# A change to a kernel

A Trainium2 kernel in raw Bass. Each change is traced through the code before it is run; then its result is given, and at the end why.

## The inputs

From the reference program:

~~~python
D_MODEL = 1024
BATCH = 1
SEQ = 256
DEPTH = 2
DEC_BATCH = 8
DEC_SEQ = 4
PAST_LEN = 1024
PAGE_SIZE = 128
HEAD_DIM = 64
N_HEADS = D_MODEL // HEAD_DIM
H_SB = N_HEADS // 2
H_MOBA = N_HEADS - H_SB
MOBA_BLOCK = 256
MOBA_TOPK = 3
NSA_HQ = N_HEADS
NSA_HKV = 4
NSA_GROUP = NSA_HQ // NSA_HKV
CMP_BLOCK = 32
CMP_STRIDE = 16
CMP_HIDDEN = 256
SLC_BLOCK = 64
SLC_TOPK = 16
WINDOW = 512
D_FF = ((8 * D_MODEL + 3 * 256 - 1) // (3 * 256)) * 256
ROPE_THETA = 10000.0
NORM_EPS = 1e-6
SB_QBLOCK = 128
GATHER_QBLOCK = 16
N_EVEN = (DEPTH + 1) // 2
N_ODD = DEPTH // 2
EVEN_IN = 3 * N_HEADS * HEAD_DIM
ODD_IN = NSA_HQ * HEAD_DIM + 6 * NSA_HKV * HEAD_DIM + 3 * NSA_HQ
NEG_BIG = -1e30
FORCE_SCORE = 1e9
kernel_name = 'hybrid_stickbreak_moba_nsa_step'
_drawn_inputs = setup_inputs
def setup_inputs(seed: int = 0) -> dict:
    key = jax.random.key(seed)
    ks = jax.random.split(key, 24)
    n_pages = PAST_LEN // PAGE_SIZE
    n_pool = (5 * DEC_BATCH * n_pages + 3) // 4
    win_eff = min(WINDOW, PAST_LEN)
    f32 = jnp.float32
    def nrm(k, shape, scale=1.0):
        return jax.random.normal(k, shape, f32) * scale
    def gain(k, shape):
        return 1.0 + 0.02 * jax.random.normal(k, shape, f32)
    page_table = jax.random.permutation(ks[0], n_pool)[:DEC_BATCH * n_pages].reshape(DEC_BATCH, n_pages).astype(jnp.int32)
    return {
        'x_prompt': nrm(ks[1], (BATCH, SEQ, D_MODEL)),
        'x_sample': nrm(ks[2], (DEC_BATCH, DEC_SEQ, D_MODEL)),
        'cache_kv0': nrm(ks[3], (N_EVEN, n_pool, PAGE_SIZE, 2, N_HEADS, HEAD_DIM)),
        'cache_kv1': nrm(ks[4], (N_ODD, n_pool, PAGE_SIZE, 4, NSA_HKV, HEAD_DIM)),
        'state_win': nrm(ks[5], (N_ODD, DEC_BATCH, win_eff, 2, NSA_HKV, HEAD_DIM)),
        'page_table': page_table,
        'g_mix0': gain(ks[6], (N_EVEN, D_MODEL)),
        'w_in0': nrm(ks[7], (N_EVEN, D_MODEL, EVEN_IN), D_MODEL ** -0.5),
        'g_q0': gain(ks[8], (N_EVEN, HEAD_DIM)),
        'g_k0': gain(ks[9], (N_EVEN, HEAD_DIM)),
        'w_out0': nrm(ks[10], (N_EVEN, N_HEADS * HEAD_DIM, D_MODEL), (N_HEADS * HEAD_DIM) ** -0.5),
        'g_mix1': gain(ks[11], (N_ODD, D_MODEL)),
        'w_in1': nrm(ks[12], (N_ODD, D_MODEL, ODD_IN), D_MODEL ** -0.5),
        'g_q1': gain(ks[13], (N_ODD, HEAD_DIM)),
        'g_k1': gain(ks[14], (N_ODD, 3, HEAD_DIM)),
        'cmp_pe': nrm(ks[15], (N_ODD, 2, CMP_BLOCK, HEAD_DIM), 0.1),
        'cmp_w1': nrm(ks[16], (N_ODD, 2, CMP_BLOCK * HEAD_DIM, CMP_HIDDEN), (CMP_BLOCK * HEAD_DIM) ** -0.5),
        'cmp_w2': nrm(ks[17], (N_ODD, 2, CMP_HIDDEN, HEAD_DIM), CMP_HIDDEN ** -0.5),
        'w_out1': nrm(ks[18], (N_ODD, NSA_HQ * HEAD_DIM, D_MODEL), (NSA_HQ * HEAD_DIM) ** -0.5),
        'g_ffn': gain(ks[19], (DEPTH, D_MODEL)),
        'w_gu': nrm(ks[20], (DEPTH, D_MODEL, 2 * D_FF), D_MODEL ** -0.5),
        'w_down': nrm(ks[21], (DEPTH, D_FF, D_MODEL), D_FF ** -0.5),
    }
def setup_inputs(seed=0):
    import zlib
    import numpy as np
    out = dict(_drawn_inputs(seed))
    spreads = {}
    factors = {'g_mix0': 2.722,
     'g_q0': 8.0,
     'g_k0': 5.224,
     'g_mix1': 2.819,
     'g_q1': 8.0,
     'g_k1': 4.141,
     'g_ffn': 2.985,
     'cmp_pe': 4.449}
    for name, (base, spread) in spreads.items():
        noise = np.random.default_rng([zlib.crc32(name.encode()), seed]).standard_normal(out[name].shape)
        drawn = base * np.exp(spread * noise) if base else spread * noise
        out[name] = __import__('jax').numpy.asarray(drawn.astype(out[name].dtype))
    for name, factor in factors.items():
        out[name] = (out[name] * factor).astype(out[name].dtype)
    return out
~~~

## The kernel

This version passes the check below. Parts that the changes do not touch are left out, as marked.

~~~python
from contextlib import ExitStack
import concourse.bass as bass
from concourse import mybir
import numpy as np
F32 = mybir.dt.float32
I32 = mybir.dt.int32
ALU = mybir.AluOpType
ACT = mybir.ActivationFunctionType
AX = mybir.AxisListType.X
P = 128
D = 1024
KD = D // P
TP, NB, NQ = 256, 8, 4
# ... lines 14 to 17 left out
HD, NH, NKV = 64, 16, 4
# ... lines 19 to 26 left out
NCS = PAST // 16 - 1
NCP = TP // 16 - 1
CH = 256
# ... lines 30 to 33 left out
SLOTS = 3
# ... lines 35 to 37 left out
NG, XB, XW = NCS // 3, 5, 170
# ... lines 39 to 46 left out
def constants():
# ... lines 48 to 59 left out
    half = HD // 2
# ... lines 61 to 63 left out
    co, si = np.cos(ang).astype(np.float32), np.sin(ang).astype(np.float32)
# ... lines 65 to 84 left out
    at, off = 0, {}
# ... lines 86 to 89 left out
def trunk(nc, off, x_prompt, x_sample, cache_kv0, cache_kv1, state_win, page_table, w_in0, w_out0, w_in1, w_out1,
# ... lines 91 to 93 left out
    with ctx:
        def sb(name, cols, dt=F32, rows=P):
            return ctx.enter_context(nc.sbuf_tensor(name, [rows, cols], dt))
        def sem(name):
            return ctx.enter_context(nc.semaphore(name))
# ... lines 99 to 102 left out
        proj_t = sb("proj", 3 * N0)
        proj = proj_t[:].rearrange("p (t n) -> p t n", t=3)
# ... lines 105 to 118 left out
        R = sb("rows", 4 * RW)[:].rearrange("p (r n) -> p r n", r=4)
        pq = sb("pq", 2944)
        qb0 = pq[:, 0:2048].rearrange("p (b i c) -> p b i c", b=NB, i=8)
# ... lines 122 to 128 stand in the diff
        gsum = [proj_t[:, b * 4096:(b + 1) * 4096].rearrange("p (i k y n) -> p i k y n", i=4, k=4, y=2) for b in range(2)]
        gtsum = kT.rearrange("p k t -> p (k t)").rearrange("p (i k n) -> p i k n", i=4, k=4)
        dsum = [proj_t[:, a:a + HK * P].rearrange("p (k n) -> p k n", k=HK) for a in (4096, 4096 + HK * P, 0, HK * P)]
# ... lines 132 to 140 left out
        ct = sb("ct", sum(n for _, n in off.values()))
# ... lines 142 to 155 left out
        osm = sb("osm", 2 * HD)[:].rearrange("p (b n) -> p b n", b=2)
        ps = [ctx.enter_context(nc.psum_tensor(f"ps{i}", [P, 512], F32)) for i in range(8)]
        def C(name, a=0, b=None, rows=P):
            o, n = off[name]
            return ct[0:rows, o + a:o + (n if b is None else b)]
        zero = C("causal", P, P + 1)
        ident = C("ident")
        def rep(ap, axis, n):
            a = ap.unsqueeze(axis)
# ... lines 165 to 171 stand in the diff
        n_sq = [sem(f"squares{i}") for i in range(4)]
        n_ac = [sem(f"squares_summed{i}") for i in range(4)]
        n_ps = [sem(f"meansq{i}") for i in range(4)]
        n_rc = [sem(f"recip{i}") for i in range(4)]
        n_rs = [sem(f"rstd{i}") for i in range(4)]
        n_x = [sem(f"normed{i}") for i in range(4)]
        L2 = range(2)
        in_p, in_e, in_q = ([sem(f"{n}{i}") for i in L2] for n in ("in_done", "in_kept", "in_sample_kept"))
        q_rc, q_rs, q_d = [sem(f"qk_recip{i}") for i in L2], [sem(f"qk_rstd{i}") for i in L2], [sem(f"roped{i}") for i in L2]
        t_p, t_e = [sem(f"qk_turned{i}") for i in L2], [sem(f"qk_kept{i}") for i in L2]
        a_s, a_g, a_m = [sem(f"pscores{i}") for i in L2], sem("psigmoids"), [sem(f"pmax{i}") for i in L2]
        a_e, a_w, a_t = [sem(f"pexp{i}") for i in L2], [sem(f"pweights{i}") for i in L2], [sem(f"pturned{i}") for i in L2]
        a_te, a_pv, a_oe = [sem(f"pkept{i}") for i in L2], [sem(f"pvdone{i}") for i in L2], [sem(f"pokept{i}") for i in L2]
        qb_z, qb_d = [sem(f"qb_zero{i}") for i in L2], [sem(f"qb_ready{i}") for i in L2]
        k_p, k_a, k_d = ([sem(f"{n}{i}") for i in range(3)] for n in ("k_turned", "k_kept_act", "k_kept_dve"))
        k_s, k_n = [sem(f"dscores{i}") for i in L2], [sem(f"dnew{i}") for i in L2]
        r_sg, r_ps = sem("dsigmoids"), [sem(f"scores_read{i}") for i in L2]
        r_m, r_e = [sem(f"dmax{i}") for i in L2], [sem(f"dexp{i}") for i in L2]
        r_w, r_t, r_te = [sem(f"dweights{i}") for i in L2], [sem(f"dturned{i}") for i in L2], [sem(f"dkept{i}") for i in L2]
        v_c, v_x = [sem(f"pv_chunk{i}") for i in L2], [sem(f"heads_picked{i}") for i in L2]
        v_t, v_e = [sem(f"o_turned{i}") for i in L2], [sem(f"o_kept{i}") for i in L2]
# ... lines 193 to 199 stand in the diff
        u_p, u_g, u_u, u_a, u_e = ([sem(f"{n}{i}") for i in L2] for n in ("gu_done", "g_summed", "u_summed", "silu_done", "act_kept"))
        u_x, u_w = sem("ffn_x_summed"), sem("gu_weights_summed")
        NUX, NUW, NDW, NDX = 6, 4 * (GU_STEPS - 1), 16, 7
        d_p, d_e = [sem(f"down_done{i}") for i in L2], [sem(f"down_added{i}") for i in L2]
        d_w, d_x = sem("down_weights_summed"), sem("act_summed")
        ch = sem("vector_chain")
# ... lines 206 to 220 left out
        w1_h = cmp_w1[0].rearrange("k (i p) n -> p k i n", p=P)
        plan = []
# ... lines 223 to 231 left out
        steps = []
        def value_steps(n):
            bp, quarter = n // 4, n % 4
            steps.append(("v", bp, quarter))
            if quarter == 3:
                steps.append(("pick", bp))
                if bp >= 1:
                    steps.append(("back", bp - 1))
        for n in range(3):
            value_steps(n)
        steps += [("turned", 0, g) for g in range(8)]
# ... lines 243 to 255 stand in the diff
            if i in V_AFTER:
                value_steps(V_AFTER[i])
# ... lines 258 to 263 stand in the diff
                entry, when = (("v0", step[1], step[2]), v_c[0], 4 * step[1] + step[2] + 1), at[step]
            elif step[0] == "turned" and step[2] == 0:
# ... lines 266 to 273 stand in the diff
            for n in range(2):
                plan.append((("out", l, n), o_p[l], 4 * (n + 1)))
            for n in range(FT // 2):
                plan.append((("gu", l, n), u_p[l], 2 * (n + 1)))
            for n in range(8):
                last = (1, 2)[n % 2], (1, 4)[n % 2]
                done = max(DOWN_ORDER[n // 2].index(x) for x in last) + 1
                plan.append((("down", l, n), d_p[l], 7 * (n // 2) + done))
# ... lines 282 to 338 left out
        def cmp_out(u, si, n):
            return ps[2 * (u % 2) + si // 2][:, (si % 2) * 169:(si % 2) * 169 + n]
        def kept_k1(eng, b, i):
            if b % 2 == 0 and i % 2 == 1:
                eng.wait_ge(k_d[2], 3 * (b // 2) + i // 2 + 1)
            else:
                eng.wait_ge(k_a[2], 9 * (b // 2) + (3 + i + 1 if b % 2 else i // 2 + 1))
        block = ctx.enter_context(nc.Block())
# ... lines 347 to 353 stand in the diff
            sp.dma_start(gc[:], gcol).then_inc(s_gain, 16)
            def late_constants():
                sp.dma_start(pages[:], page_table.rearrange("b n -> (b n)").unsqueeze(0)).then_inc(s_const, 16)
                sp.dma_start(ct[:, n_first:], consts[:, n_first:]).then_inc(s_const, 16)
                sp.dma_start(gr[:], grow).then_inc(s_const, 16)
                sp.dma_start(pec[:], pecol).then_inc(s_const, 16)
                sp.dma_start(w2[:, :, :, :], cmp_w2[0].rearrange("k (h p) n -> p k h n", p=P)).then_inc(s_const, 16)
            i = 0
            for name, _, _ in plan:
                kind = name[0]
                if kind == "late":
                    late_constants()
# ... lines 366 to 378 stand in the diff
                    sp.wait_ge(freed, value)
                    if before[0] == "down":
                        sp.wait_ge(d_w, NDW * before[1] + 4 * (before[2] // 2 + 1))
                s = i % SLOTS
# ... lines 383 to 402 left out
                elif kind in ("k0", "v0"):
                    if name == ("k0", 0):
                        sp.wait_ge(s_const, 80)
# ... lines 406 to 420 left out
                else:
                    jobs = [(slot.rearrange("p (i n) -> p i n", i=16), w1_h[:, name[1]])]
                assert len(jobs) == n_dmas(name)
                for dst, src in jobs:
                    if isinstance(src, tuple):
                        c, b, pg, part = src
                        src = c[page(sp, b, pg), :, part, :].rearrange("g s n -> (g s) n")
                    sp.dma_start(dst, src).then_inc(s_slot[s], 16)
        @block.tensor
        def _(pe):
# ... lines 431 to 438 stand in the diff
                        last = turn(ps[2 * t + j][:, i * P:i * P + WT[t]],
                                    proj[0:WT[t], t, (4 * j + i) * P:(4 * j + i + 1) * P], WT[t])
                    last.then_inc(x_t, 1)
# ... lines 442 to 477 left out
            def turn_qk(l, which):
                for i in which:
# ... lines 480 to 491 left out
                    cols = [c + j * P for j in range(4)] if c is not None else [1536, 1664, 2048, 2176]
# ... lines 493 to 535 left out
            def decode_k0():
                pe.wait_ge(qb_d[0], 1)
                for cc in range(17):
                    if cc < 16:
                        src = take(pe, "k0", cc)
                    for pp in range(4):
                        for p in range(2 * pp, 2 * pp + 2) if cc < 16 else ():
                            i = cc * 8 + p
                            if i >= 3:
                                pe.wait_ge((k_a, k_d)[(i - 3) % 2][0], (i - 3) // 2 + 1)
# ... lines 546 to 550 left out
                        if cc >= 1:
                            c = cc - 1
                            g, pg = c // 8, c % 8
                            if c in (8, 12) and pp == 0:
                                pe.wait_ge(r_sg, (c - 4) // 4)
                            if c in (8, 12) and pp == 2:
                                pe.wait_ge(r_ps[0], (c - 4) // 4)
                            pe.wait_ge(k_a[0], c * 4 + pp + 1)
                            pe.wait_ge(k_d[0], c * 4 + pp + 1)
# ... lines 560 to 575 left out
                        last.then_inc(k_n[0], 1)
            def turn_o(l, i):
                pe.wait_ge(v_x[l], i + 1)
                if i >= 1:
# ... lines 580 to 586 stand in the diff
                    pe.wait_ge(r_ps[0], 3 * (g + 1))
                    pe.wait_ge(r_sg, 3 * (g + 1))
                y, c0 = i // 3, 4 * (i % 3)
                n = g * 6 + i
                if n >= 1:
                    pe.wait_ge(r_te[0], n)
                for c in range(c0, min(c0 + 4, 9)):
                    w = P if c < 8 else TS
                    last = turn(ps[(4, 7)[g]][0:w, (c - c0) * P:(c - c0 + 1) * P], R[:, 3 * y, c * P:c * P + w])
# ... lines 596 to 679 left out
                        last = mm(out[x], lhs[x][:, k, :], rhs[x][:, k, :], start=k == 0, stop=k == HK - 1)
                    last.then_inc(d_p[l], 1)
            def second(kp):
# ... lines 683 to 688 stand in the diff
                            for e in range(2):
                                for hf in range(2):
                                    a = b2 * 252 + (2 * e + par) * NCS
                                    last = mm(ps[7][par * 64:par * 64 + 64, b2 * P + e * NCS:b2 * P + (e + 1) * NCS], w2[:, 0, hf, :],
                                              hid[:, hf, a:a + NCS], start=hf == 0, stop=hf == 1)
                    else:
                        for h in range(NKV):
                            for hf in range(2):
                                a = b2 * 252 + h * NCS
                                last = mm(ps[7][0:NCS, b2 * KVW + h * HD:b2 * KVW + (h + 1) * HD], hid[:, hf, a:a + NCS], w2[:, 1, hf, :],
                                          start=hf == 0, stop=hf == 1)
                last.then_inc(c_w, 1)
            cmp_src = [None]
            def turn_cmp(kp, g):
# ... lines 703 to 714 stand in the diff
                s, n = PRODUCTS[si], 169 if kp % 4 == 0 else 168
                if part == 0:
                    if i == 0:
                        pe.wait_ge(r_ps[0], 5)
                        pe.wait_ge(r_sg, 5)
# ... lines 720 to 729 stand in the diff
                        pe.wait_ge(c_x, 4 * kp + si + 1)
                for o in range(4 * part, 4 * part + 4):
                    last = mm(cmp_out(u, si, n), w1s(s, o)[:, hf * P:(hf + 1) * P], XS[(4 * kp + si) % XB][:, o, 0:n],
                              start=o == 0, stop=o == 7)
                if part == 1:
                    last.then_inc(c_h, 1)
# ... lines 736 to 759 left out
            def prompt1():
# ... lines 761 to 788 left out
                def values(j):
# ... lines 790 to 794 left out
                    X = [PTp[:, e, :] for e in range(2)]
# ... lines 796 to 815 left out
            def compressed_and_new(g):
                if g >= 1:
                    pe.wait_ge(r_ps[1], g)
# ... lines 819 to 843 left out
            def importance(g):
                pe.wait_ge(i_w, g + 1)
                if g >= 3:
                    pe.wait_ge(v_e[1], g - 2)
# ... lines 848 to 887 left out
            prompt0()
            decode_k0()
            for step in steps:
# ... lines 891 to 896 stand in the diff
                elif step[0] == "v":
                    values0(*step[1:])
                elif step[0] == "back":
                    turn_o(0, step[1])
                elif step[0] == "turned":
                    turn_cmp(*step[1:])
                elif step[0] == "second":
                    second(step[1])
                elif step[0] == "product":
                    product(*step[1:])
            pe.wait_ge(a_oe[0], 8)
            pe.wait_ge(v_e[0], 4)
            pe.wait_ge(c_we, NB)
# ... lines 910 to 947 left out
            pe.wait_ge(v_e[1], 4)
# ... lines 949 to 957 left out
        def _(act):
            f = nc.scalar.activation
            def copy(out, in_):
                return f(out, in_, ACT.Copy)
            for j in range(2):
                for t in range(3):
                    act.wait_ge(x_t, 3 * j + t + 1)
                    v = ps[2 * t + j][:, :].rearrange("p (i n) -> p i n", i=4)
                    copy(hT[:, 4 * j:4 * j + 4, t * P:t * P + WT[t]], v[:, :, 0:WT[t]]).then_inc(x_e, 1)
# ... lines 967 to 970 left out
            def project_in(l):
# ... lines 972 to 982 left out
                for i, n in enumerate(IN_ORDER[l]):
# ... lines 984 to 995 left out
                    else:
                        f(proj[0:TS, 2, n * 512:n * 512 + w], ps[b + 2][0:TS, 0:w], ACT.Copy, scale=rt[0:TS, 2:3]).then_inc(in_e[l], 1)
# ... lines 998 to 1021 left out
            def prompt0():
# ... lines 1023 to 1036 left out
                def keep(h):
# ... lines 1038 to 1040 left out
                    copy(PTp[:, h % 2, 0:384], ps[2 + h % 2][:, 0:384]).then_inc(a_te[0], 1)
                def keep_out(h):
                    if h % 2 == 1:
                        act.wait_ge(a_pv[0], h + 1)
                        copy(oT[:, h // 2, 0:TP], ps[4 + (h // 2) % 2][:, 0:TP]).then_inc(a_oe[0], 1)
# ... lines 1046 to 1053 left out
            def keep_k0(lo, hi):
                for cc in range(lo, hi):
                    for p in range(0, 8, 2):
# ... lines 1057 to 1060 left out
                        copy(KT[:, cc % 2, p, :], ps[5 + i % 3][:, :]).then_inc(k_a[0], 1)
                        if (cc, p // 2) in EARLY_TURNS:
                            keep_p0(0, EARLY_TURNS.index((cc, p // 2)))
            def sigmoids0(g):
# ... lines 1065 to 1068 left out
                for j in range(2):
                    for row, s in ((0, SC), (1, -SC)):
                        last = f(R[:, row, j * 512:(j + 1) * 512], ps[j][:, :], ACT.Sigmoid, scale=s)
                    last.then_inc(r_sg, 1)
                for row, s in ((0, SC), (1, -SC)):
                    last = f(R[:, row, PAST:PAST + TS], ps[4][:, 0:32], ACT.Sigmoid, scale=s)
                last.then_inc(r_sg, 1)
            def exp0(g):
                act.wait_ge(r_m[0], g + 1)
                f(R[:, 3, 0:PAST + TS], R[:, 3, 0:PAST + TS], ACT.Exp, scale=SC, bias=st[:, 40:41],
                  accum_out=st[:, 41:42]).then_inc(r_e[0], 1)
# ... lines 1080 to 1086 stand in the diff
                last.then_inc(v_e[l], 1)
            def keep_p0(g, i):
                y, c0 = i // 3, 4 * (i % 3)
                act.wait_ge(r_t[0], g * 6 + i + 1)
# ... lines 1091 to 1093 left out
                if i % 3 < 2:
                    last = copy(PT0[:, y, c0:c0 + 4, :], v)
# ... lines 1096 to 1104 left out
                        act.wait_ge(u_e[l], n)
                    f(R[:, 1, 0:2 * T], R[:, 0, 0:2 * T], ACT.Silu).then_inc(u_a[l], 1)
            def keep_cmp(kp, g):
                b2, i2, half = g // 4, g // 2 % 2, g % 2
# ... lines 1109 to 1117 stand in the diff
                act.wait_ge(c_h, 4 * (u + 1))
                if u >= 1:
                    act.wait_ge(c_y, u)
                f(twice[:, 0, 0:n], cmp_out(u, 0, n), ACT.Copy, scale=2.0)
                f(twice[:, 1, 0:n], cmp_out(u, 1, n), ACT.Copy, scale=2.0)
                copy(half_sum[0][:, 0:n], cmp_out(u, 2, n)).then_inc(c_a, 1)
            def silu_cmp(u):
                kp, hf = u // 2, u % 2
                act.wait_ge(c_y, u + 1)
# ... lines 1127 to 1129 left out
                f(hid[:, hf, :], pq[:, 2048:2048 + 504], ACT.Silu, scale=0.5, bias=cb[:, j:j + 1]).then_inc(c_he, 1)
            def prompt1():
# ... lines 1132 to 1138 left out
                def keep(h):
# ... lines 1140 to 1142 left out
                    X = PTp[:, h % 2, :]
                    copy(X[:, 0:384], ps[4][:, 0:384])
                    copy(X[:, 384:768], ps[5][:, 0:384])
                    copy(X[0:NCP, 768:1024], ps[6][0:NCP, 0:256]).then_inc(a_te[1], 1)
                def keep_out(h):
                    if h % 2 == 1:
                        act.wait_ge(a_pv[1], h + 1)
                        copy(oT[:, h // 2, 0:TP], ps[7][:, 0:TP]).then_inc(a_oe[1], 1)
# ... lines 1151 to 1168 left out
            def keep_k1(b):
                for i in range(0, 6, 2 - b % 2):
# ... lines 1171 to 1173 left out
                    copy(KT[:, b % 2, i, :], ps[6 + i % 2][:, :]).then_inc(k_a[2], 1)
# ... lines 1175 to 1194 left out
            for step in steps:
                if step[0] == "weights":
                    keep_p0(1, step[1])
                elif step[0] == "back":
                    keep_o(0, step[1])
                elif step[0] == "turned":
# ... lines 1201 to 1207 stand in the diff
                        if u == 15:
                            silu_cmp(15)
            squares(1, o_e[0])
# ... lines 1211 to 1214 left out
            for t in range(3):
                last = f(gates[0:WT[t], t, :], proj[0:WT[t], t, N1 - 48:N1], ACT.Sigmoid)
            last.then_inc(g_s, 1)
            for j in range(4):
# ... lines 1219 to 1221 left out
                f(hidp[:, j, :], ps[PCMP_BANKS[j]][:, 0:NKV * NCP], ACT.Silu, bias=cb[:, j:j + 1]).then_inc(p_he, 1)
# ... lines 1223 to 1239 left out
            for t in range(3):
                for j in range(2):
                    act.wait_ge(y_t, 2 * t + j + 1)
                    if t == 0 and j == 0:
                        act.wait_ge(s_kv, 48 + 16 * 5 + 16 * NB)
                    copy(proj[0:WT[t], t, j * 512:(j + 1) * 512], ps[2 * t + j][0:WT[t], :]).then_inc(y_e, 1)
        @block.vector
        def _(dve):
# ... lines 1248 to 1272 left out
            def norm_rope(l):
                A, B = R[:, 0, 0:512], R[:, 1, 0:512]
                h0 = 0
                for gi, (n, c, H, g) in enumerate(ROPED[l]):
# ... lines 1277 to 1279 left out
                    for t in range(3):
                        w = WT[t]
                        X = proj[0:w, t, c:c + H * HD]
# ... lines 1283 to 1292 left out
                    for t in range(3):
                        w = WT[t]
                        X = proj[0:w, t, c:c + H * HD].rearrange("p (h d) -> p h d", h=H)
                        a = A[0:w, 0:H * HD].rearrange("p (h d) -> p h d", h=H)
                        b = B[0:w, 0:H * HD].rearrange("p (h d) -> p h d", h=H)
                        co, si = C("cos", t * HD, (t + 1) * HD, w), C("sin", t * HD, (t + 1) * HD, w)
# ... lines 1299 to 1306 left out
            def prompt0():
# ... lines 1308 to 1323 left out
                def second(h):
# ... lines 1325 to 1395 left out
            def pick(l, i):
                H = (8, NKV)[l]
# ... lines 1398 to 1400 left out
                A = R[:, 2, 512:512 + H * HD]
# ... lines 1402 to 1408 left out
            def ffn(l):
# ... lines 1410 to 1455 left out
                if l == 1:
                    dve.wait_ge(s_kv, 48 + 16 * 5 + 16 * NB)
# ... lines 1458 to 1463 left out
                def sum_act(lo, hi):
# ... lines 1465 to 1467 left out
                    tt(t[2], a[1][1], a[0][1], ALU.subtract).then_inc(d_x, 1)
                    tt(t[1], a[1][1], t[0], ALU.subtract).then_inc(d_x, 1)
                    dve.wait_ge(d_x, NDX * l + (3 if lo == 0 else 6))
                    tt(t[3], a[1][0], t[1], ALU.subtract).then_inc(d_x, 1)
# ... lines 1472 to 1505 left out
                for n in range(1, GU_STEPS):
# ... lines 1507 to 1513 left out
                    if n == 6:
                        dve.wait_ge(u_e[l], HK // 2 + 1)
                        tt(tsum[0], act[0][1], act[0][0], ALU.subtract).then_inc(d_x, 1)
# ... lines 1517 to 1522 left out
                    add_down(cg)
            def keep_cmp(kp, g):
                b2, i2, half = g // 4, g // 2 % 2, g % 2
# ... lines 1526 to 1534 stand in the diff
                dve.wait_ge(k_a[1], 8 * kp + 8)
                dve.wait_ge(k_d[1], 8 * kp + 8)
                before = 4 * kp + si - XB
                if before >= 0:
# ... lines 1539 to 1558 stand in the diff
                m3 = cmp_out(u, 3, n)
                dve.wait_ge(c_a, u + 1)
                if u >= 1:
                    dve.wait_ge(c_he, u)
                link(tt(s, t, m3, ALU.add))
                tt(yc[:, 0:n, 1], t, m3, ALU.subtract)
                last = tt(yc[:, 0:n, 0], s, twice[:, 0, 0:n], ALU.add)
                if n == 169:
                    link(last)
                    j = 2 * (u // 8) + u % 2
                    ts(cb[:, j:j + 1], yc[:, 168, 0:1], 0.5, None, ALU.mult)
                tt(yc[:, 0:n, 2], s, twice[:, 1, 0:n], ALU.subtract).then_inc(c_y, 1)
            def keep_second(kp):
# ... lines 1572 to 1578 left out
                last.then_inc(c_we, 1)
            def prompt1():
# ... lines 1581 to 1597 left out
                def first(h):
                    W, b, parts = views(h)
                    A, B = ps[2 * (h % 2)], ps[2 * (h % 2) + 1]
# ... lines 1601 to 1610 left out
                def second(h):
# ... lines 1612 to 1623 left out
            def keep_k1(b):
                for i in range(1, 6, 2):
# ... lines 1626 to 1628 left out
                    v.tensor_copy(KT[:, 0, i, :], ps[7][:, :]).then_inc(k_d[2], 1)
# ... lines 1630 to 1652 left out
            def rows1(g):
# ... lines 1654 to 1664 left out
                tt(W[:, WIN:WIN + TS], ps[3][:, 96:128], new, ALU.add).then_inc(r_ps[1], 1)
                dve.wait_ge(r_ps[1], g + 1)
# ... lines 1667 to 1674 left out
            dve.wait_ge(s_gain, 16)
# ... lines 1676 to 1680 left out
            dve.wait_ge(s_const, 80)
# ... lines 1682 to 1698 left out
            for step in steps:
                if step[0] == "pick":
                    pick(0, step[1])
                elif step[0] == "turned":
                    keep_cmp(*step[1:])
                elif step[0] == "sums":
                    for si in range(4):
                        sum_chunks(0, si)
                elif step[0] == "second":
                    keep_second(step[1])
# ... lines 1709 to 1720 stand in the diff
            norm_rope(1)
            prompt1()
            dve.wait_ge(g_l, 64)
# ... lines 1724 to 1739 left out
        def _(pool):
            flat_state = state_win[0].rearrange("b w two h d -> b w (two h d)")
            flat_win = win_sample[0].rearrange("b w two h d -> b w (two h d)")
            pool.wait_ge(s_const, 80)
# ... lines 1744 to 1769 left out
            for t in range(2):
                pool.dma_start(kv[t], proj[:, t, D:N0]).then_inc(s_kv, 16)
            pool.dma_start(kv0_sample[0].rearrange("b q two h d -> (b q) (two h d)"), proj[0:TS, 2, D:N0]).then_inc(s_kv, 16)
# ... lines 1773 to 1780 left out
            for b in range(NB):
                pool.dma_start(flat_win[b, 0:WIN - NQ, :], flat_state[b, NQ:WIN, :]).then_inc(s_out, 16)
            for i, (name, _, _) in enumerate(ringed):
# ... lines 1784 to 1787 left out
                for dst, (c, b, pg, part) in page_jobs_cmp(ring[:, i % SLOTS, :], name[1], 1):
                    pool.dma_start(dst, c[page(pool, b, pg), :, part, :].rearrange("g s n -> (g s) n")).then_inc(s_half[i % SLOTS], 16)
# ... lines 1790 to 1797 left out
            for t in range(2):
                rows = slice(t * P, (t + 1) * P)
                pool.dma_start(kv1_prompt[0, 0, rows].rearrange("p k h d -> p (k h d)"), proj[:, t, NQ1:NQ1 + 4 * KVW]).then_inc(s_kv, 16)
                pool.dma_start(win_prompt[0, 0, rows].rearrange("p k h d -> p (k h d)"), proj[:, t, NQ1 + 4 * KVW:NQ1 + 6 * KVW]).then_inc(s_kv, 16)
            pool.dma_start(kv1_sample[0].rearrange("b q k h d -> (b q) (k h d)"), proj[0:TS, 2, NQ1:NQ1 + 4 * KVW]).then_inc(s_kv, 16)
            for b in range(NB):
                pool.dma_start(flat_win[b, WIN - NQ:WIN, :], proj[b * NQ:(b + 1) * NQ, 2, NQ1 + 4 * KVW:NQ1 + 6 * KVW]).then_inc(s_kv, 16)
            pool.wait_ge(g_s, 1)
            for b in range(NB):
                pool.dma_start(gate_scratch[b].rearrange("h q r -> q h r"),
                               gates[b * NQ:(b + 1) * NQ, 2, :].rearrange("q (h r) -> q h r", r=3)).then_inc(g_d, 16)
# ... lines 1809 to 1841 left out
def kernel(**inputs):
# ... lines 1843 to 1854 left out
    args = [nc.dram_tensor("in_" + n, a.shape, mybir.dt.from_np(a.dtype), kind="ExternalInput").ap() for n, a in arrays.items()]
    args += [nc.dram_tensor(f"out_{i}", s, F32, kind="ExternalOutput").ap() for i, s in enumerate(_OUTS)]
    args.append(nc.dram_tensor("gate_scratch", (NB, NH, NQ, 3), F32, kind="Internal").ap())
# ... lines 1858 to 1860 left out
~~~

## The check

Each version is built for the chip and then run in the instruction-level simulator with its race detector on. The run must end, and the outputs must be finite and agree with the reference within bounds. A version can fail by a data race, a semaphore race, a deadlock, NaN or inf, wrong values, a read of memory that it has not written, or a refusal by the build. The simulator fills memory that was never written with NaN and refuses most reads of bytes that still belong to an earlier tile. The race detector takes semaphore waits and drains, with what follows from them, as order. Queue order serves between TensorE's matmuls and transposes, except in the row-tile case below; on another engine it does not order a compute instruction's write after an earlier compute instruction's read, whatever the distance. It also counts as data races, when nothing orders them, two engines on one PSUM bank and 32-partition quadrant, reads included; two matmuls from different row tiles of one tiling mode into one bank and quadrant; and two Pool instructions in which different Q7 cores both read or both write the same 16 partitions, the cores being counted from each operand's start partition. A wait on an engine's compute instruction covers its earlier compute instructions. Most reads of SBUF or PSUM bytes last written under another tensor's name are refused, padding included.

## Change 1, to the kernel above

~~~diff
--- before.py
+++ after.py
@@ -122,7 +122,7 @@
         PT0 = qT.rearrange("p k t -> p (k t)").rearrange("p (y c n) -> p y c n", y=2, c=9)
         qb1 = pq[:, 0:1024].rearrange("p (b i c) -> p b i c", b=NB, i=2)
         PT1 = pq[:, 1024:2944].rearrange("p (j n) -> p j n", j=15)
-        KR = [x.rearrange("p (h n o) -> p h n o", h=NKV, o=8)
+        KR = [x.rearrange("p (h o n) -> p h o n", h=NKV, o=8)
               for x in (kT.rearrange("p k t -> p (k t)")[:, 0:2048], pq[:, 0:2048])]
         yc = pq[:, 2048:2048 + 507].rearrange("p (n r) -> p n r", r=3)
         half_sum = [pq[:, a:a + 169] for a in (2560, 2732)]
@@ -165,7 +165,7 @@
             shape = list(a.shape)
             shape[axis] = n
             return a.broadcast_to(shape)
-        s_gain, s_x, s_first, s_const, s_kv, s_out, s_w1 = (sem(n) for n in ("s_gain", "s_x", "s_first", "s_const", "s_kv", "s_out", "s_w1"))
+        s_gain, s_x, s_const, s_kv, s_out, s_w1 = (sem(n) for n in ("s_gain", "s_x", "s_const", "s_kv", "s_out", "s_w1"))
         s_slot = [sem(f"s_slot{i}") for i in range(SLOTS)]
         s_half = [sem(f"s_half{i}") for i in range(SLOTS)]
         x_t, x_e, y_t, y_e = sem("x_turned"), sem("x_kept"), sem("y_turned"), sem("y_kept")
@@ -193,7 +193,7 @@
         i_m, i_e, i_w, i_p = sem("cmp_max"), sem("cmp_exp"), sem("cmp_probs"), sem("importance")
         i_r = sem("importance_read")
         c_b, c_x, c_h, c_he, c_w, c_we = (sem(n) for n in ("cmp_weights_summed", "cmp_data_summed", "cmp_hidden", "cmp_silu", "cmp_out", "cmp_kept"))
-        c_a, c_y = sem("cmp_doubled"), sem("cmp_combined")
+        c_a, c_y, s_w2 = sem("cmp_doubled"), sem("cmp_combined"), sem("cmp_last_weights")
         p_h, p_he, p_w, p_we = (sem(n) for n in ("pcmp_hidden", "pcmp_silu", "pcmp_out", "pcmp_kept"))
         g_s, g_d, g_l, g_p = sem("gates_done"), sem("gates_stored"), sem("gates_rows"), sem("gates_prompt")
         o_p, o_e = [sem(f"out_done{i}") for i in L2], [sem(f"out_added{i}") for i in L2]
@@ -243,13 +243,14 @@
         steps.append(("sums", 0))
         for i in range(64):
             kp, a = i // 8, i % 8
-            if kp < 7 and a < 4:
-                steps.append(("turned", kp + 1, 2 * a))
+            ta = a - (kp == 0)
+            if kp < 7 and 0 <= ta < 4:
+                steps.append(("turned", kp + 1, 2 * ta))
             if a == 3 and kp >= 1:
                 steps.append(("second", kp - 1))
             steps.append(("product", i, 0))
-            if kp < 7 and a < 4:
-                steps.append(("turned", kp + 1, 2 * a + 1))
+            if kp < 7 and 0 <= ta < 4:
+                steps.append(("turned", kp + 1, 2 * ta + 1))
             steps.append(("product", i, 1))
             if 13 <= i < 19:
                 steps.append(("weights", i - 13))
@@ -258,6 +259,8 @@
         steps.append(("second", 7))
         steps.append(("back", 3))
         at = {s: n for n, s in enumerate(steps)}
+        seconds_before = [sum(at[("second", k)] < at[("back", i)] for k in range(8)) for i in range(4)]
+        backs_before = [sum(at[("back", i)] < at[("second", k)] for i in range(4)) for k in range(8)]
         freed_at = []
         for step in steps:
             if step[0] == "v":
@@ -266,8 +269,9 @@
                 entry, when = (("cmp", step[1]), k_p[1], 8 * (step[1] + 1)), at[("turned", step[1], 7)]
             else:
                 continue
-            if len(freed_at) >= SLOTS and freed_at[-SLOTS] > at[("product", 29, 1)] and (("w1r", 1), None, 0) not in plan:
-                plan.append((("w1r", 1), None, 0))
+            for hf in range(2):
+                if len(freed_at) >= SLOTS and freed_at[-SLOTS] >= at[("product", 26 + 4 * hf, 1)] and (("w1r", 1, hf), None, 0) not in plan:
+                    plan.append((("w1r", 1, hf), None, 0))
             plan.append(entry)
             freed_at.append(when)
         def ffn_plan(l):
@@ -347,7 +351,7 @@
         @block.sync
         def _(sp):
             n_first = off["group"][0]
-            sp.dma_start(ct[:, 0:n_first], consts[:, 0:n_first]).then_inc(s_first, 16)
+            sp.dma_start(ct[:, 0:n_first], consts[:, 0:n_first]).then_inc(s_x, 16)
             for t in range(2):
                 sp.dma_start(proj[:, t, 0:D], x_prompt[0, t * P:(t + 1) * P, :]).then_inc(s_x, 16)
             sp.dma_start(proj[0:TS, 2, 0:D], x_sample.rearrange("b q d -> (b q) d")).then_inc(s_x, 16)
@@ -366,13 +370,15 @@
                     continue
                 if kind == "w1r":
                     if name[1] == 0:
+                        cols = slice(0, CH)
                         sp.wait_ge(t_p[0], 12)
                         sp.wait_ge(s_kv, 48)
                     else:
-                        sp.wait_ge(c_h, 30)
+                        cols = slice(name[2] * P, (name[2] + 1) * P)
+                        sp.wait_ge(c_h, 28 + 4 * name[2])
                     for t in range(2):
-                        sp.dma_start(proj[:, t, 0:8 * CH].rearrange("p (i n) -> p i n", n=CH),
-                                     w1_h[:, name[1], 8 * t:8 * t + 8, :]).then_inc(s_w1, 16)
+                        sp.dma_start(proj[:, t, 0:8 * CH].rearrange("p (i n) -> p i n", n=CH)[:, :, cols],
+                                     w1_h[:, name[1], 8 * t:8 * t + 8, cols]).then_inc(s_w2 if name[1:] == (1, 1) else s_w1, 16)
                     continue
                 if i >= SLOTS:
                     before, freed, value = ringed[i - SLOTS]
@@ -431,8 +437,7 @@
             mm = nc.tensor.matmul
             def turn(out, in_, rows=P):
                 return nc.tensor.transpose(out, in_, C("ident", 0, rows, rows))
-            pe.wait_ge(s_x, 48)
-            pe.wait_ge(s_first, 16)
+            pe.wait_ge(s_x, 64)
             for j in range(2):
                 for t in range(3):
                     for i in range(4):
@@ -580,7 +585,9 @@
                     pe.wait_ge(v_e[l], i)
                 if l == 1:
                     pe.wait_ge(i_r, min(i + 3, 4))
-                turn(ps[4][0:64, P:2 * P], osm[:, i % 2, :]).then_inc(v_t[l], 1)
+                if l == 0:
+                    pe.wait_ge(c_we, seconds_before[i])
+                turn(ps[7 - 3 * l][0:64, P:2 * P], osm[:, i % 2, :]).then_inc(v_t[l], 1)
             def turn_weights0(g, i):
                 if i == 0:
                     pe.wait_ge(r_w[0], 2 * (g + 1))
@@ -683,6 +690,8 @@
                 pe.wait_ge(c_he, 2 * kp + 2)
                 if kp >= 1:
                     pe.wait_ge(c_we, kp)
+                if backs_before[kp]:
+                    pe.wait_ge(v_e[0], backs_before[kp])
                 for b2 in range(2):
                     if kp < 4:
                         for par in range(2):
@@ -703,12 +712,15 @@
                 b2, i2, half = g // 4, g // 2 % 2, g % 2
                 if g == 0:
                     cmp_src[0] = take(pe, "cmp", kp)
-                if 8 * kp + g >= 1:
-                    pe.wait_ge(k_a[1], 8 * kp + g)
-                    pe.wait_ge(k_d[1], 8 * kp + g)
+                if 8 * kp + g == 1:
+                    pe.wait_ge(r_ps[0], 6)
+                    pe.wait_ge(r_sg, 6)
+                if 8 * kp + g >= 2:
+                    pe.wait_ge(k_a[1], 8 * kp + g - 1)
+                    pe.wait_ge(k_d[1], 8 * kp + g - 1)
                 for r in range(4):
                     a = (b2 * NPG + half * 4 + r) * KVW + i2 * P
-                    last = turn(ps[6][:, r * P:(r + 1) * P], cmp_src[0][:, a:a + P])
+                    last = turn(ps[6 - 2 * half][:, r * P:(r + 1) * P], cmp_src[0][:, a:a + P])
                 last.then_inc(k_p[1], 1)
             def product(i, part):
                 kp, hf, si, u = i // 8, i // 4 % 2, i % 4, i // 4
@@ -720,10 +732,10 @@
                         pe.wait_ge(s_w1, 32)
                     if i == 32:
                         pe.wait_ge(s_w1, 64)
-                    if i % 32 == 2:
-                        pe.wait_ge(c_b, i // 32 * 2 + 1)
-                    if i % 32 == 3:
-                        pe.wait_ge(c_b, i // 32 * 2 + 2)
+                    if i == 36:
+                        pe.wait_ge(s_w2, 32)
+                    if i in (2, 3, 34, 35, 38, 39):
+                        pe.wait_ge(c_b, 2 * (kp // 4 + hf * (kp == 4)) + si - 1)
                     if si == 0 and u >= 2:
                         pe.wait_ge(c_y, u - 1)
                     if hf == 0:
@@ -891,6 +903,7 @@
                 if step[0] == "weights":
                     if step[1] == 0:
                         pe.wait_ge(c_we, 1)
+                        pe.wait_ge(v_e[0], 1)
                     turn_weights0(1, step[1])
                     if step[1] == 5:
                         pe.wait_ge(r_te[0], 12)
@@ -1080,7 +1093,7 @@
             def keep_o(l, i):
                 act.wait_ge(v_t[l], i + 1)
                 for b2 in range(2):
-                    v = ps[4][0:64, P + 64 * b2:P + 64 * b2 + 64].rearrange("p (i e q) -> p i e q", e=2, q=NQ)
+                    v = ps[7 - 3 * l][0:64, P + 64 * b2:P + 64 * b2 + 64].rearrange("p (i e q) -> p i e q", e=2, q=NQ)
                     c = TP + (2 * i + b2) * NQ
                     for e in range(2):
                         last = copy(oT[e * 64:e * 64 + 64, :, c:c + NQ], v[:, :, e, :])
@@ -1109,9 +1122,10 @@
                 act.wait_ge(k_p[1], 8 * kp + g + 1)
                 if kp >= 1 and g % 4 == 0:
                     act.wait_ge(c_x, 4 * kp)
-                x = ps[6][0:64, :].rearrange("p (n o r) -> p n o r", o=8, r=2)
+                x = ps[6 - 2 * half][0:64, :].rearrange("p (n o r) -> p n o r", o=8, r=2)
                 for par in range(2):
-                    last = copy(KR[b2][par * 64:par * 64 + 64, 2 * i2, 32 * half:32 * half + 32, :], x[:, :, :, par])
+                    last = copy(KR[b2][par * 64:par * 64 + 64, 2 * i2, :, 32 * half:32 * half + 32],
+                                x[:, :, :, par].rearrange("p n o -> p o n"))
                 last.then_inc(k_a[1], 1)
             def double(u):
                 n = 169 if u // 2 % 4 == 0 else 168
@@ -1201,7 +1215,7 @@
                     keep_cmp(*step[1:])
                 elif step[0] == "product" and step[2] == 1:
                     u, si = step[1] // 4, step[1] % 4
-                    if si == 0 and u >= 1:
+                    if si == 1 and u >= 1:
                         silu_cmp(u - 1)
                     if si == 3:
                         double(u)
@@ -1526,9 +1540,10 @@
                 dve.wait_ge(k_p[1], 8 * kp + g + 1)
                 if kp >= 1 and g % 4 == 0:
                     dve.wait_ge(c_x, 4 * kp)
-                x = ps[6][64:128, :].rearrange("p (n o r) -> p n o r", o=8, r=2)
+                x = ps[6 - 2 * half][64:128, :].rearrange("p (n o r) -> p n o r", o=8, r=2)
                 for par in range(2):
-                    last = v.tensor_copy(KR[b2][par * 64:par * 64 + 64, 2 * i2 + 1, 32 * half:32 * half + 32, :], x[:, :, :, par])
+                    last = v.tensor_copy(KR[b2][par * 64:par * 64 + 64, 2 * i2 + 1, :, 32 * half:32 * half + 32],
+                                         x[:, :, :, par].rearrange("p n o -> p o n"))
                 last.then_inc(k_d[1], 1)
             def sum_chunks(kp, si):
                 s, p, k = PRODUCTS[si], kp % 4, kp // 4
@@ -1539,20 +1554,24 @@
                     dve.wait_ge(c_h, 8 * (before // 4) + 4 + before % 4 + 1)
                 X = XS[(4 * kp + si) % XB]
                 for b2 in range(2):
-                    x = [KR[b2][:, :, c:c + 3 * NG - 2:3, :].rearrange("p h m o -> p o h m") for c in range(4)]
+                    x = [KR[b2][:, :, :, c:c + 3 * NG - 2:3] for c in range(4)]
                     a, b, op = ((x[0], x[2], ALU.subtract), (x[1], x[2], ALU.add), (x[2], x[1], ALU.subtract), (x[1], x[3], ALU.subtract))[s]
-                    last = tt(X[:, :, b2 * 84:b2 * 84 + 84].rearrange("p o (h m) -> p o h m", h=NKV), a, b, op)
+                    last = tt(X[:, :, b2 * 84:b2 * 84 + 84].rearrange("p o (h m) -> p h o m", h=NKV), a, b, op)
                 if p == 0:
                     lo, hi = (pec[:, k * 16 + 8 * e:k * 16 + 8 * e + 8].unsqueeze(2) for e in range(2))
                     last = ts(X[:, :, 168:169], lo if s == 0 else hi, -1.0 if s == 2 else 1.0, None, ALU.mult)
                 last.then_inc(c_x, 1)
-            def sum_w1(k):
-                A, B = proj[:, 0, 0:8 * CH], proj[:, 1, 0:8 * CH]
-                dve.wait_ge(s_w1, 32 * (k + 1))
-                dve.wait_ge(c_h, 32 * k)
-                tt(proj[:, 2, 0:8 * CH], A, B, ALU.add).then_inc(c_b, 1)
-                tt(proj[:, 0, 8 * CH:12 * CH], A[:, 0:4 * CH], B[:, 0:4 * CH], ALU.subtract)
-                tt(proj[:, 1, 8 * CH:12 * CH], A[:, 4 * CH:8 * CH], B[:, 4 * CH:8 * CH], ALU.subtract).then_inc(c_b, 1)
+            def sum_w1(k, hf=0):
+                cols = slice(hf * P, (hf + 1) * P) if k else slice(0, CH)
+                def part(t, c):
+                    return proj[:, t, c * CH:(c + 4) * CH].rearrange("p (i n) -> p i n", n=CH)[:, :, cols]
+                dve.wait_ge(s_w2 if hf else s_w1, 32 if hf else 32 * (k + 1))
+                if k:
+                    dve.wait_ge(c_h, 28 + 4 * hf)
+                tt(part(2, 0), part(0, 0), part(1, 0), ALU.add)
+                tt(part(2, 4), part(0, 4), part(1, 4), ALU.add).then_inc(c_b, 1)
+                tt(part(0, 8), part(0, 0), part(1, 0), ALU.subtract)
+                tt(part(1, 8), part(0, 4), part(1, 4), ALU.subtract).then_inc(c_b, 1)
             def combine(u):
                 n = 169 if u // 2 % 4 == 0 else 168
                 t, s = half_sum[0][:, 0:n], half_sum[1][:, 0:n]
@@ -1709,12 +1728,15 @@
                 elif step[0] == "product" and step[2] == 1:
                     i = step[1]
                     kp, a = i // 8, i % 8
-                    if a % 4 == 3:
-                        combine(i // 4)
-                    if i == 31:
-                        sum_w1(1)
-                    if kp < 7 and 3 <= a < 7:
-                        sum_chunks(kp + 1, a - 3)
+                    if i == 63:
+                        combine(15)
+                    elif i and a % 4 == 0:
+                        combine(i // 4 - 1)
+                    if i in (28, 32):
+                        sum_w1(1, i // 32)
+                    sa = a - 3 - (kp == 0)
+                    if kp < 7 and 0 <= sa < 4:
+                        sum_chunks(kp + 1, sa)
             project_out(0)
             ffn(0)
             norm_rows(2)
~~~

### Trace

1. Hunks in order.
 - KR view goes from (h n o) to (h o n), same bytes.
 - `s_first` goes; its DMA increments `s_x`. `s_w2` is new.
 - Turned steps of kp 0 shift by one product; `seconds_before` and `backs_before` are new.
 - The `w1r` entry for k=1 splits into two column halves, on `s_w1` and `s_w2`.
 - PE waits `s_x` 64.
 - `turn_o(0)` moves from bank 4 to bank 7, with new waits on `c_we`. `second` waits on `v_e`.
 - `turn_cmp` alternates banks 6 and 4, its waits loosened by one.
 - `product` has new `c_b` and `s_w2` waits.
 - ACT and DVE follow: `keep_o`, `keep_cmp`, `silu_cmp` at si 1, `sum_chunks` views, `sum_w1` halves, `combine` four products later.

2. KR. With 2048 columns, h=4, o=8, n is 64. `keep_cmp` writes `[.., h, :, 32*half:+32]`, shape [64, 8, 32], from x rearranged to p o n, also [64, 8, 32]. The reader slices `c:c+61:3`: 21 columns, c=3 ending at 63. Its shape [128, 4, 8, 21] matches the output `p h o m` over 84 columns. There are three free dimensions on every operand, as before. Four halves (i2, half) fill each b2; every byte read is written.

3. `s_x`. Four DMAs of 16 give 64, and PE waits for all of them. ACT starts behind `x_t`, so it inherits this order. Any further user of `s_x` or `s_first` is in lines left out.

4. `turn_cmp` banks. n = 8kp+g; half = g%2, so even n uses bank 6 and odd n bank 4. Turn n must follow keep n-2; `wait_ge(k_a[1], 8 * kp + g - 1)` demands n-1 keeps, that is 0..n-2. n=2 waits 1, n=9 waits 8, n=63 waits 62; `k_d` is alike. Does n=1 meet older bank 4 readers? The new scores at `ps[4][:, 0:32]` are read under the third increment of each g; `r_ps` 6 and `r_sg` 6 cover g=1, and ACT's earlier copies of bank 4 (`keep_out`, early `keep_p0(0)`) come earlier on ACT. The printed step loop of DVE contains no row work, so those increments do not depend on later PE steps. ACT takes partitions 0-63 and DVE 64-127: different quadrants.

5. Bank 7 now has `second`, `turn_o(0)` and g=1 `turn_weights0`. `turn_o` waits `c_we` for every second placed before it; `second(kp)` waits `c_we` kp and `v_e` for every back before it. Weights sit after products 13 to 18; only second 0 (before product 11) precedes, and `c_we` 1 fits. Which backs precede? `V_AFTER` is left out. `keep_p0(1,..)` overwrites PT0, which pairs 0 and 1 still read as g=0 and pairs 2 and 3 need as g=1. On that reading values 0..7 come before and 8..15 after; value 7 brings `("back", 0)` and value 11 brings back 1, so `v_e` 1 is exact. After weights 5 PE waits `r_te` 12, which frees the bank for second 1 before product 19. No same-bank pair is left unordered here.

6. Delayed `combine` and `silu_cmp`. `combine(u)` now runs at DVE product 4u+4, and 15 at 63. `double(u)` is at ACT product 4u+3 and waits `c_y` u, from `combine(u-1)` at step 4u: earlier. `combine(u)` waits `c_he` u, from `silu_cmp(u-1)` at ACT step 4u+1: earlier. PE at product 4u waits `c_y` u-1, from `combine(u-2)` at step 4u-4. `second(kp-1)`, before product 8kp+3, needs `c_he` 2kp: `combine(2kp-1)` at 8kp, silu at 8kp+1. At the end, `combine(14)` is at 60, silu 14 at 61, double 15, combine 15 and silu 15 at 63, then second 7. Every wait points to an earlier step or to work placed before it in its own step, so no cycle forms. Banks 0 to 3 are reused only after `c_y`, which follows `c_a` and DVE's read of `m3`.

7. Sums shift. For kp=0, turned(1,0..7) lie at products 1..4, and `sum_chunks(1,0)` follows product (4,1), after `keep_cmp(1,7)`. `sum_chunks(1,3)` at 7 waits `c_h` 7, product 6. Keeps of kp 2 start at product 8 and wait `c_x` 8, already issued. For kp 1, sums at 11..14: `sum_chunks(2,0)` waits `c_h` 8. Product 8 needs `c_x` 5, from step 4. All are reachable.

8. Weight halves. The hf=0 columns are last read by products 24..27 in the k=0 pass, so `c_h` 28 frees them; hf=1 by 28..31, so `c_h` 32. DMA and DVE use exactly those numbers. `s_w1` reaches 64 and `s_w2` 32, waited in full. Is a raw weight still being read by `sum_w1(0)`? Products 2 and 3 waited `c_b` 1 and 2, so `c_h` 28 covers it. `c_b`: 2, then 4, then 6. Product 34: 2*1+2-1=3; 35: 4; 38: 2*2+1=5; 39: 6. The first increment sits on the second add, and a wait on it covers the first add. Column halves are disjoint bytes, so loading hf=1 beside reading hf=0 does not conflict.

9. Can SP block? `("w1r",1,0)` stands before an entry whose slot frees at or after product (26,1). Such a slot is freed by cmp 4 (turned (4,7), just before product (27,1)) or by a value at 26 or later; a value step comes only after `("product", i, 1)`, and with two further entries between, the user of the new entry comes after product 27. So `c_h` 28 is reached without it. For hf=1 a slot freed from product 30 on implies a user after product 31; `c_h` 32 is reached. Entries before have slots freed earlier, so SP arrives in time for product 32. Does DVE's stop at step 32 starve PE? turn (5,2) needs `k_d` 41 and (5,3) needs 42, both issued before; (5,4) waits, but `sum_w1(1,1)` needs only product 31 and SP. That the list does contain a slot freed after 30 rests on hidden `V_AFTER`; the old condition (`>` product 29) asked almost the same.

10. `hid`: `silu_cmp(2kp)` now comes at step 8kp+5, later than `second(kp-1)`; its wait lies in left-out lines and the move only eases it. After the loop, `a_oe`, `v_e` 4 and `c_we` 8 precede projection; `c_he` 16 puts ACT's bank 4 reads before it.

11. Weighing. No fault follows from the printed lines. The riskiest access is transposing into bank 4 at n=1, closed by `pe.wait_ge(r_ps[0], 6)` and `pe.wait_ge(r_sg, 6)`; next is sharing bank 7, closed by the two step-derived counts. Remaining risk lies in hidden places: the bank of `values0`, `V_AFTER`, and other users of `s_x`. The expected outcome is a pass.

Verdict before the run: it passes the check (chance of passing: 80 in 100).

### Result

The version passed the check. It also gave the right result on a Trainium2 chip.

## Why change 1 passed

A near version failed with a semaphore race:

~~~text
SemaphoreRace: SP (I-2547) increments semaphore 106:s_w1 from 64 to 80 and is not ordered after DVE (I-13439)'s wait for it >= 64, which can be met by SP (I-2285) (incremented it to 48), SP (I-2286) (incremented it to 64) and also by SP (I-2286) (incremented it to 64) and this update: on hardware the wait may pass after either.
~~~

From that version to this one (the hunks that bear on the fault; 4 others are left out):

~~~diff
--- before.py
+++ after.py
@@ -194,5 +194,5 @@
         i_r = sem("importance_read")
         c_b, c_x, c_h, c_he, c_w, c_we = (sem(n) for n in ("cmp_weights_summed", "cmp_data_summed", "cmp_hidden", "cmp_silu", "cmp_out", "cmp_kept"))
-        c_a, c_y = sem("cmp_doubled"), sem("cmp_combined")
+        c_a, c_y, s_w2 = sem("cmp_doubled"), sem("cmp_combined"), sem("cmp_last_weights")
         p_h, p_he, p_w, p_we = (sem(n) for n in ("pcmp_hidden", "pcmp_silu", "pcmp_out", "pcmp_kept"))
         g_s, g_d, g_l, g_p = sem("gates_done"), sem("gates_stored"), sem("gates_rows"), sem("gates_prompt")
@@ -352,5 +352,5 @@
         def _(sp):
             n_first = off["group"][0]
-            sp.dma_start(ct[:, 0:n_first], consts[:, 0:n_first]).then_inc(s_first, 16)
+            sp.dma_start(ct[:, 0:n_first], consts[:, 0:n_first]).then_inc(s_x, 16)
             for t in range(2):
                 sp.dma_start(proj[:, t, 0:D], x_prompt[0, t * P:(t + 1) * P, :]).then_inc(s_x, 16)
@@ -1565,5 +1566,5 @@
                 def part(t, c):
                     return proj[:, t, c * CH:(c + 4) * CH].rearrange("p (i n) -> p i n", n=CH)[:, :, cols]
-                dve.wait_ge(s_w1, 32 * (k + hf + 1))
+                dve.wait_ge(s_w2 if hf else s_w1, 32 if hf else 32 * (k + 1))
                 if k:
                     dve.wait_ge(c_h, 28 + 4 * hf)
~~~

The place most easily broken is the weight load in two column halves. SP issues half 1 after `sp.wait_ge(c_h, 28 + 4 * name[2])`, that is `c_h` 32, reached by PE at product 31. DVE waits for half 0 in `sum_w1(1, 0)` at step 28. Up to product 31 no printed PE wait needs anything DVE issues after that wait: product 28 asks `c_y` 6, from `combine(5)` at step 24. DVE may therefore still stand at its wait when half 1 lands.

In the near version both halves incremented `s_w1`, and the message names this: the increment from 64 to 80 is not ordered after DVE's wait for 64. The Trainium skill's DMA page gives the harm: with two DMAs in flight on one semaphore, early completions of the later one can fill the count, so DVE could sum weights that have not landed.

This version sends half 1 to its own semaphore: `s_w2 if name[1:] == (1, 1) else s_w1`, with waits of 32 on `s_w2` in `sum_w1` and at product 36. `s_w1` now ends at 64. The earlier wait for 32 is safe: half 0 needs `c_h` 28, behind products 2 and 3, which wait for `c_b` 1 and 2.

`s_first` could fold into `s_x` because PE waits for all four DMAs, 64; that this pays for `s_w2` is likely, not shown.

The trace in hindsight. Step 8 decided it, though only in part: it counts `s_w1` to 64 and `s_w2` to 32, "waited in full", but never asks whether half 1's increments could meet DVE's wait for half 0, the risk the near version shows. Step 11 ranks bank 4 and bank 7 as riskiest instead and leaves this out.

Step 1 is false in "`combine` four products later": `combine(u)` moves from product 4u+3 to 4u+4, one later, and `combine(15)` stays at 63. Step 6 uses the right places.

Steps 5 and 9 rested on the left-out `V_AFTER`, and step 3 left other users of `s_x` open; the pass shows no fault there in the simulator, and the chip run gave the right result.

To carry over. When one DMA load is split into parts that count on one semaphore, check, for every wait for the earlier count, that each later part's issue is ordered after that wait or after the increments that it counts; if it is ordered after neither, order it so, wait for the total of all parts, or give the later part its own semaphore.
